# A change to a kernel

A Trainium2 kernel in raw Bass for eight cores. Each change is traced through the code before it is run; then its result is given, and at the end why.

## The inputs

From the reference program:

~~~python
D_MODEL = 1024
BATCH = 8
SEQ = 4096
DEPTH = 2
N_EVEN = (DEPTH + 1) // 2
N_ODD = DEPTH // 2
D_A = D_MODEL // 2
CONV_WIDTH = 31
CONV_PAD = CONV_WIDTH // 2
N_POOL = 4
POOL_WINDOWS = (2, 4, 8, 16)
D_B = D_MODEL // 2
G_POOL = D_B // N_POOL
N_FOURIER = 4
D_C = D_MODEL // 2
H_C = D_C // N_FOURIER
N_SGU = 4
D_D = D_MODEL // 2
H_D = D_D // N_SGU
CHUNK = 128
D_IN_EVEN = 2 * D_A + D_B
D_IN_ODD = D_C + 2 * D_D
D_MIX = D_A + D_B
D_FF = ((8 * D_MODEL // 3 + 255) // 256) * 256
EPS = 1e-6
kernel_name = "hybrid_conv_pool_fourier_sgu_encoder"
def setup_inputs(seed: int = 0) -> dict:
    key = jax.random.key(seed)
    ks = jax.random.split(key, 24)
    f32 = jnp.float32
    nrm = lambda k, shape, scale: jax.random.normal(k, shape, f32) * scale
    return {
        'x': jax.random.normal(ks[0], (BATCH, SEQ, D_MODEL), f32),
        'mix_norm_g': 1.0 + nrm(ks[1], (DEPTH, D_MODEL), 0.02),
        'ffn_norm_g': 1.0 + nrm(ks[2], (DEPTH, D_MODEL), 0.02),
        'ev_w_in': nrm(ks[3], (N_EVEN, D_MODEL, D_IN_EVEN), D_MODEL ** -0.5),
        'ev_conv_w': nrm(ks[4], (N_EVEN, CONV_WIDTH, D_A), CONV_WIDTH ** -0.5),
        'ev_conv_b': nrm(ks[5], (N_EVEN, D_A), 0.02),
        'ev_ln_g': 1.0 + nrm(ks[6], (N_EVEN, D_A), 0.02),
        'ev_ln_b': nrm(ks[7], (N_EVEN, D_A), 0.02),
        'ev_pool_w': nrm(ks[8], (N_EVEN, N_POOL, G_POOL, G_POOL), G_POOL ** -0.5),
        'ev_pool_scale': 1.0 + nrm(ks[9], (N_EVEN, N_POOL, G_POOL), 0.02),
        'ev_w_out': nrm(ks[10], (N_EVEN, D_MIX, D_MODEL), D_MIX ** -0.5),
        'od_w_in': nrm(ks[11], (N_ODD, D_MODEL, D_IN_ODD), D_MODEL ** -0.5),
        'od_fourier_w': nrm(ks[12], (N_ODD, N_FOURIER, H_C, H_C), H_C ** -0.5),
        'od_v_ln_g': 1.0 + nrm(ks[13], (N_ODD, N_SGU, H_D), 0.02),
        'od_v_ln_b': nrm(ks[14], (N_ODD, N_SGU, H_D), 0.02),
        'od_spatial_w': nrm(ks[15], (N_ODD, N_SGU, CHUNK, CHUNK), CHUNK ** -0.5),
        'od_spatial_b': 1.0 + nrm(ks[16], (N_ODD, N_SGU, CHUNK), 0.02),
        'od_w_out': nrm(ks[17], (N_ODD, D_MIX, D_MODEL), D_MIX ** -0.5),
        'ffn_w_gate': nrm(ks[18], (DEPTH, D_MODEL, D_FF), D_MODEL ** -0.5),
        'ffn_w_up': nrm(ks[19], (DEPTH, D_MODEL, D_FF), D_MODEL ** -0.5),
        'ffn_w_down': nrm(ks[20], (DEPTH, D_FF, D_MODEL), D_FF ** -0.5),
        'final_norm_g': 1.0 + nrm(ks[21], (D_MODEL,), 0.02),
    }
~~~

## The kernel

This version passes the check below. Parts that the changes do not touch are left out, as marked.

~~~python
import numpy as np
from contextlib import ExitStack
import concourse.bass as bass
import concourse.mybir as mybir
from concourse.bass_utils import run_bass_kernel_spmd
F32 = mybir.dt.float32
BF16 = mybir.dt.bfloat16
AF = mybir.ActivationFunctionType
ALU = mybir.AluOpType
S = 4096
D = 1024
DFF = 2816
NT = S // 128
NJ = DFF // 128
EPS = 1e-6
NSLOT = 4
class Eng:
    def __init__(self, es, nc, eng, name):
        self.e = eng
# ... lines 20 to 23 left out
    def wait(self, sem, val):
        k = id(sem)
        if self.seen.get(k, 0) >= val:
            return
        self.e.wait_ge(sem, val)
        self.seen[k] = val
# ... lines 30 to 43 left out
class K:
# ... lines 45 to 63 left out
    def take(self, key, lo, hi):
# ... lines 65 to 71 left out
        self.spans.append((lo, hi, d))
        return d
    def buf(self, name, off, shape, dt, n=None):
        sz = 2 if dt == BF16 else 4
        fs = int(np.prod(shape)) * sz
        self.uid += 1
        assert self.base + off + fs * (n or 1) <= self.end, name
        full = [128] + ([n] if n else []) + list(shape)
        t = self.nc.alloc_sbuf_tensor_at("%s_%d" % (name, self.uid), full, dt, offset=self.base + off,
                                          align_bytes=16)
        deps = []
        old = list(self.spans)
        for i in range(n or 1):
            lo, hi = off + i * fs, off + (i + 1) * fs
            d = Dep()
            d.key = (name, i)
            for (l, h, o) in old:
                if l < hi and lo < h:
                    o.dead = True
                    for ev in list(o.w.values()) + list(o.r.values()):
                        put(d.r, ev)
            self.spans.append((lo, hi, d))
            deps.append(d)
        return t, (deps if n else deps[0])
    def lazy(self, name, off, shape, dt, n, parts=None):
        fs = int(np.prod(shape)) * (2 if dt == BF16 else 4)
        self.uid += 1
        t = self.nc.alloc_sbuf_tensor_at("%s_%d" % (name, self.uid), [128, n] + list(shape), dt,
                                         offset=self.base + off, align_bytes=16)
        return t, Lazy(self, name, off, fs, parts)
    def split(self, d, n):
        out = []
        lo, hi = [(l, h) for (l, h, o) in self.spans if o is d][0]
        for i in range(n):
# ... lines 106 to 108 left out
            self.spans.append((lo, hi, x))
            out.append(x)
        return out
    def _pre(self, eng, reads, writes, addw=()):
        assert not any(d.dead for d in list(reads) + list(writes) + list(addw)), "bytes given away"
        for d in reads:
            for ev in d.w.values():
                eng.wait(*ev)
        for d in writes:
            for ev in list(d.w.values()) + list(d.r.values()):
                eng.wait(*ev)
        for d in addw:
            for ev in d.r.values():
                eng.wait(*ev)
    def _post(self, ev, reads, writes, addw=()):
# ... lines 124 to 130 left out
    def op(self, eng, fn, reads=(), writes=(), addw=()):
        self._pre(eng, reads, writes, addw)
        ev = eng.sig(fn(eng.e))
        self._post(ev, reads, writes, addw)
        return ev
    def mm(self, mms, reads=(), writes=(), addw=()):
# ... lines 137 to 139 left out
        for m in mms:
            o, l, r, st, sp = m[:5]
# ... lines 142 to 144 left out
            ins = self.nc.tensor.matmul(o, lhsT=l, rhs=r, start=st, stop=sp)
# ... lines 146 to 182 left out
KB = 1024
# ... lines 184 to 186 left out
def make_consts():
# ... lines 188 to 197 left out
    c["ident"] = np.eye(128, dtype=np.float32)
# ... lines 199 to 216 left out
IN_SHAPES = {
    "x": [NT, 128, D],
    "norm_g": [5, 128, D],
    "ev_w_in": [3, 8, 128, 512], "od_w_in": [3, 8, 128, 512],
    "ev_w_out": [8, 2, 128, 512], "od_w_out": [8, 2, 128, 512],
    "ffn_wgu": [2, NJ, 4, 128, 512],
    "ffn_wd": [2, NJ, 2, 128, 512],
# ... lines 224 to 232 left out
    "ident": [128, 128],
# ... lines 234 to 244 left out
def build():
    nc = bass.Bass("TRN2", target_bir_lowering=False)
    T = {n: nc.dram_tensor(n, s, F32, kind="ExternalInput").ap() for n, s in IN_SHAPES.items()}
    out = nc.dram_tensor("out", [NT, 128, D], F32, kind="ExternalOutput").ap()
    xres = nc.dram_tensor("xres", [NT, 128, D], F32, kind="Internal").ap()
    xr1 = nc.dram_tensor("xr1", [NT, 128, D], F32, kind="Internal").ap()
    xnat = nc.dram_tensor("xnat", [NT, 128, D], F32, kind="Internal").ap()
    hdr = nc.dram_tensor("hdr", [NT, 128, D], BF16, kind="Internal").ap()
    by_phase = lambda a: a.rearrange("(f t) (q p) d -> f p (t q) d", f=2, p=16)
    cdr = nc.dram_tensor("cdr", [S, 512], BF16, kind="Internal").ap()
    with ExitStack() as es:
# ... lines 256 to 267 left out
        k.op(pool, lambda e: e.memset(epsd[:], float(D * EPS)), writes=[d_epsd])
# ... lines 269 to 278 left out
        def load_gbc(idx, off, psum):
            t, d = k.buf("gbc", off, [D], F32)
            k.dma(sp, [(t[:], T["norm_g"][idx])], writes=[d])
# ... lines 282 to 285 left out
            return (o, wr), lambda: k.op(dve, lambda e: e.tensor_scalar(
                out=o, in0=t[:], scalar1=float(np.sqrt(D)), scalar2=None, op0=ALU.mult), reads=[d], writes=wr)
# ... lines 288 to 303 left out
        class Norm:
            def __init__(self, gbc, hb):
                self.gbc, self.d_gbc = gbc or (None, None)
                self.hb = hb
                self.st = {}
            def stat(self, t, ap, dep):
                s = rr("ss", 8)
                h, d_h = self.hb.next()
                self.st[t] = [s, ap, dep, h, d_h]
# ... lines 313 to 315 left out
            def scale(self, t):
                s, ap, dep, h, d_h = self.st[t]
# ... lines 318 to 320 left out
            def tr(self, t):
                h, d_h = self.st[t][3:]
                k.dma(sp, [(BIG[:, t, :, :], h)], reads=[d_h], writes=dB[t], transpose=True)
            def tr_pe(self, t, ident, d_ident, eng=1):
                h, d_h = self.st[t][3:]
                b = k.banks(2)
                pv = ps[:, b:b + 2, :].rearrange("p b (k q) -> p (b k) q", q=128)
                k.mm([(pv[:, kk, :], h[:, kk * 128:(kk + 1) * 128], ident[:], True, True) for kk in range(8)],
                     reads=[d_h, d_ident], writes=[psd[b], psd[b + 1]])
                evac(eng, BIG[:, t, :, :], pv, [psd[b], psd[b + 1]], dB[t])
            def store(self, t):
                h, d_h = self.st[t][3:]
                k.dma(sp, [(by_phase(hdr)[t // 16, t % 16], h)], reads=[d_h], addw=[d_hdr[t // 16]], own=d_h)
        def dma_runs(q, o, i, **kw):
            return k.dma(q, [(o.rearrange("p (b n) -> p b n", n=512), i.rearrange("b p n -> p b n"))], **kw)
        def h_tr(t):
            k.dma(sp, [(BIG[:, t, :, :], hdr[t])], reads=[d_hdr[t // 16]], writes=dB[t], transpose=True)
        def evac(which, o, i, reads, writes=(), addw=()):
# ... lines 339 to 342 left out
        def load_w_in(name, off):
            w, d = k.buf("w_in", off, [8, 512], BF16, 3)
            for i in range(3):
                k.dma(pool, [(w[:, i, :, :], T[name][i].rearrange("k p n -> p k n"))], writes=[d[i]])
            return w, d
        def load_w_out(name, off, after=()):
            w, d = k.buf("w_out", off, [D], BF16, 8)
            for i in (4, 6, 0, 2):
                dma_runs(pool, w[:, i:i + 2, :].rearrange("p k n -> p (k n)"),
                         T[name][i:i + 2].rearrange("k b p n -> (k b) p n"), reads=list(after), writes=d[i:i + 2])
            return w, d
        class Weights:
# ... lines 355 to 358 left out
            def fetch(self, upto):
                while self.n < min(upto, 4 * NJ):
                    s = self.n % NSLOT
                    dma_runs(pool, self.w[:, s].rearrange("p a b c -> p (a b c)"), T["ffn_wgu"][self.l, self.n % NJ],
                             writes=[self.d[s]])
                    self.n += 1
        class OutProj:
            def __init__(self, nrm, wo, d_wo, src, src_dep, dst, dst_dep, xr):
                self.nrm, self.wo, self.d_wo = nrm, wo, d_wo
                self.src, self.src_dep, self.dst, self.dst_dep = src, src_dep, dst, dst_dep
                self.xr = xr
                self.st = {}
            def load(self, t):
                x, d = self.xr.next()
                self.st[t] = [x, d, None]
                k.dma(sp, [(x, self.src(t))], reads=[self.src_dep[t]] if self.src_dep else [], writes=[d])
            def mm(self, t, part=None):
                if self.st[t][2] is None:
                    self.st[t][2] = k.banks(2)
                b = self.st[t][2]
# ... lines 379 to 381 left out
                for nh in range(2):
                    k.mm([(ps[:, b + nh, :], BIG[:, t, kk, :], self.wo[:, kk, nh * 512:(nh + 1) * 512], kk == 4, kk == 3,
                           [self.d_wo[kk]]) for kk in sel],
                         reads=[dB[t][0 if h else 1] for h in hs],
                         **({"addw": [psd[b + nh]]} if part == 1 else {"writes": [psd[b + nh]]}))
            def add(self, t):
                x, d, b = self.st[t]
# ... lines 389 to 391 left out
                self.nrm.stat(t, x, d)
        def ffn(l, W, op, nrm, gfin, xr, src, src_dep, bg=None, pre_down3=None, bgd=None, wdt=None, wd_at=None, pro=None, mid=None):
            last = nrm is None
            wd, d_wd = wdt or k.lazy("wd", 108 * KB, [D], BF16, NJ)
            gT, d_gT2 = k.lazy("gT", 64 * KB, [1024], BF16, NJ, 2)
            tmp, d_tmp = k.buf("tmp", 204 * KB, [512], F32)
            for c in range(4):
                st = {}
                def up(j, tg):
                    s = (c * NJ + j) % NSLOT
                    t0 = c * 8 + tg * 4
                    bl = []
                    for gu in range(2):
                        b = k.banks(1)
                        bl.append(b)
# ... lines 407 to 414 left out
                def s_load(i):
                    t = c * 8 + i
                    x, d = xr.next()
                    st[i] = [x, d, None]
# ... lines 419 to 421 left out
                def s_mm(i):
                    if st[i][2] is None:
                        st[i][2] = k.banks(2)
                    b = st[i][2]
                    if last and c * 8 + i == NT - 1:
                        for c0, c1, bb in last_cols(b):
                            k.mm([(ps[:, bb, 0:c1 - c0], gT[:, j, i * 128:(i + 1) * 128], wd[:, j, c0:c1],
                                   j == 0, j == NJ - 1, [d_gT2[j][i // 4], d_wd[j]]) for j in range(NJ)],
                                 writes=[psd[bb]])
                        return
                    if c == 0 and not last and i < 2:
                        if i == 1:
                            return
                        st[1][2] = k.banks(2)
                        for js in (range(6, NJ), range(6)):
                            for ii in range(2):
                                for nh in range(2):
                                    bb = st[ii][2] + nh
                                    k.mm([(ps[:, bb, :], gT[:, j, ii * 128:(ii + 1) * 128],
                                           wd[:, j, nh * 512:(nh + 1) * 512], j == 6, j == 5,
# ... lines 442 to 444 left out
                    for nh in range(2):
                        k.mm([(ps[:, b + nh, :], gT[:, j, i * 128:(i + 1) * 128], wd[:, j, nh * 512:(nh + 1) * 512],
                               j == 0, j == NJ - 1, [d_gT2[j][i // 4], d_wd[j]]) for j in range(NJ)],
                             writes=[psd[b + nh]])
                def s_add(i):
                    t = c * 8 + i
                    x, d, b = st[i]
# ... lines 452 to 455 left out
                    if not last:
                        k.dma(sp, [(by_phase(xnat)[t // 16, t % 16], x)], reads=[d], addw=[d_xnat[t // 16]], own=d)
                        nrm.stat(t, x, d)
                        nrm.scale(t)
# ... lines 460 to 507 left out
                order += [(j, tg) for j in range(4, NJ) for tg in range(2)]
                steps = {}
                if c < 3:
                    for n in range(8):
                        s = 3 + 2 * n if c == 0 else 1 + (5 * n) // 2
                        t = 8 * (c + 1) + n
                        for pr, (j, fn) in enumerate(((s + 2, op.nrm.scale), (s + 2, op.nrm.tr), (max(0, s - 2), op.load),
                                                      (s + 1, op.mm), (s + 1, op.add))):
                            steps.setdefault(j, []).append((pr, n, fn, t))
                for j, tg in order:
# ... lines 518 to 526 left out
                    W.fetch(c * NJ + j + 1 + NSLOT)
                    for _, _, fn, t in sorted(steps.get(j, []), key=lambda x: x[:2]):
                        fn(t)
                    for n in wd_at.get(j, []) if c == 0 else []:
                        dma_runs(pool, wd[:, n, :], T["ffn_wd"][l, n], writes=[d_wd[n]])
                    if bg is not None:
                        bg(c, j)
                    if j == NJ - 1:
# ... lines 535 to 537 left out
                for i in range(11):
                    if i >= 3 and not last:
                        nrm.store(c * 8 + i - 3)
# ... lines 541 to 548 left out
        xin, d_xin = k.buf("xin", 132 * KB, [D], F32, 4)
        xin2, d_xin2 = k.buf("xin2", 80 * KB, [D], F32, 4)
        ident, d_ident = k.buf("ident", sm0 + 160, [128], BF16)
# ... lines 552 to 557 left out
        k.dma(sp, [(xin[:, 0], T["x"][0])], writes=[d_xin[0]])
        grow, d_grow = k.buf("grow", 170 * KB, [D], F32)
        ones32, d_ones32 = k.buf("ones32", 174 * KB, [128], F32)
        k.op(dve, lambda e: e.memset(ones32[:], float(np.sqrt(D))), writes=[d_ones32])
        k.dma(sp, [(grow[0:1, :], T["norm_g"][0][0:1, :])], writes=[d_grow])
        w_in, d_w1 = k.buf("w_in", 108 * KB, [8, 512], BF16, 3)
        WP, WA, WG = 0, 1, 2
        d_w = [k.split(d, 2) for d in d_w1]
        def w_load(i, h):
            c0, c1 = 256 * h, 256 * h + 256
            k.dma(pool, [(w_in[:, i, :, c0:c1], T["ev_w_in"][i].rearrange("k p n -> p k n")[:, :, c0:c1])],
                  writes=[d_w[i][h]])
        def n_load(t):
            x, d = x_at(t)
            gate = [] if t < 8 else [d_w[WA][1]] if t < 10 else d_w[WP]
            k.dma(pool if t < 8 else sp, [(x, T["x"][t])], reads=gate, writes=[d])
        k.dma(pool, [(ident[:], T["ident"])], writes=[d_ident])
        for t in range(1, 4):
            n_load(t)
        w_load(WG, 0)
        k.op(act, lambda e: e.activation(out=silw[:, 0:2], in_=silw[:, 0:2], func=AF.Sigmoid), writes=[d_silw])
        def warmup(n):
            b = k.banks(1)
            k.mm([(ps[:, b, :], warm[:, 0:128], warm[:], True, True) for _ in range(n)], reads=[d_warm],
                 writes=[psd[b]])
        warmup(12)
# ... lines 584 to 586 left out
        hb3, hb2 = ring("hb", 148 * KB, [D], BF16, 3), ring("hb2", 98 * KB, [D], BF16, 2)
        nrm = Norm(gbc0, Ring(hb3.s + hb2.s))
# ... lines 589 to 599 left out
        U, d_U = k.lazy("U", 64 * KB, [64, 16, 8], BF16, 2)
        k.op(dve, lambda e: e.memset(onesr[:], 1.0), writes=[d_onesr])
        def late_consts(t):
            if t == 9:
                dma_runs(pool, wsh[:].rearrange("p a b -> p (a b)"), T["ev_conv"], writes=[d_wsh])
            if t == 12:
                k.dma(pool, [(maskf[:], T["mask"])], writes=[d_mask])
                k.dma(pool, [(brow[0:1, :], T["ev_conv_b"])], writes=[d_brow])
                k.dma(pool, [(pwT[:], T["ev_pool_wT"])], writes=[d_pwT])
                k.dma(act, [(evec[:], T["ev_vec"])], writes=[d_evec])
                for v in (0, 272):
                    k.op(pool, lambda e: e.memset(UT[:, :, :, v:v + 16], 0.0), addw=[x for d in d_UT for x in d])
        def n_stat(t):
            nrm.stat(t, *x_at(t))
# ... lines 614 to 619 left out
        def pq_out(tq, g, b, eng=0):
            hi = tq // 4
            evac(eng, BIG[:, 4 * tq:4 * tq + 4, 4 * hi + g, :], ps[:, b, :].rearrange("p (t q) -> p t q", t=4),
# ... lines 623 to 627 left out
        def ag(t):
            hf, p = divmod(t, 16)
            bl = []
            for w in (WG, WA):
                b = k.banks(1)
                bl.append(b)
# ... lines 634 to 648 left out
        def gate(t, h):
            b = half_mm(WG, t, h)
# ... lines 651 to 654 left out
        def val(t, h):
            b = half_mm(WA, t, h)
            s = sgs[t, h]
            k.op(dve, lambda e: e.tensor_tensor(out=U[:, 0, 32 * h:32 * h + 32, t, :],
                                                in0=sgh[:, s, :].rearrange("q (g c) -> q g c", c=8),
                                                in1=ps[:, b, 0:256].rearrange("q (g c) -> q g c", c=8), op=ALU.mult),
                 reads=[d_sgh[s], psd[b]], addw=[d_U[0]])
# ... lines 662 to 665 left out
        def tt(o, a, b_, op, reads, writes=(), addw=()):
            k.op(dve, lambda e: e.tensor_tensor(out=o, in0=a, in1=b_, op=op), reads=reads, writes=writes, addw=addw)
        def pool_units(f, bufs, edge, d_edge, sub, d_sub, left):
# ... lines 669 to 677 left out
            for sl in range(2):
                q0 = 64 * sl
                for g in range(4):
# ... lines 681 to 686 left out
                        tt(S0[:, 0:15, ja:jb], X(0, 15, g, qa, qb), X(1, 16, g, qa, qb), ALU.add, dX(0, 16),
                           writes=[dS0])
                        n = 64 - ja + (1 if sl == 0 else 0)
                        tt(S0[:, 15, ja:ja + n], X(15, 16, g, qa, qa + n).rearrange("p o q -> p (o q)"),
                           X(0, 1, g, qa + 1, qa + 1 + n).rearrange("p o q -> p (o q)"), ALU.add, dX(0, 16), addw=[dS0])
                        if sl == 1:
                            if f == 0:
                                r0 = BIG[:, 16:32, 4 + g, 0]
                                rd = [dB[16 + o][1] for o in range(7)]
                                tt(S0[:, 0:6, 65], r0[:, 0:6], r0[:, 1:7], ALU.add, rd, addw=[dS0])
                                tt(S0[:, 15:16, 64], X(15, 16, g, 127, 128).rearrange("p o q -> p (o q)"), r0[:, 0:1],
                                   ALU.add, rd + dX(15, 16), addw=[dS0])
                            else:
                                k.op(dve, lambda e: e.memset(S0[:, 0:15, 65:66], 0.0), addw=[dS0])
                                k.op(dve, lambda e: e.tensor_copy(out=S0[:, 15, 64:65], in_=X(15, 16, g, 127, 128)
                                                                  .rearrange("p o q -> p (o q)")),
                                     reads=dX(15, 16), addw=[dS0])
                        if col is not None:
                            k.op(dve, lambda e: e.memset(S0[:, 0:(15 if col == 0 else 8), 0:1], 0.0), addw=[dS0])
                            x0 = X(0, 1, g, q0, q0 + 1).rearrange("p o q -> p (o q)")
                            if col == 0:
                                k.op(dve, lambda e: e.tensor_copy(out=S0[:, 15, 0:1], in_=x0), reads=dX(0, 1),
                                     addw=[dS0])
                            else:
                                h, d_h = col
                                tt(S0[:, 8:15, 0], h[:, 0:7], h[:, 1:8], ALU.add, [d_h], addw=[dS0])
                                tt(S0[:, 15, 0:1], h[:, 7:8], x0, ALU.add, [d_h] + dX(0, 1), addw=[dS0])
                    units.append(first)
                    cur, nxt = (S0, dS0), (S1, dS1)
                    sh = 2
                    while sh < w:
                        def level(cur=cur, nxt=nxt, sh=sh):
                            (a, da), (b_, db) = cur, nxt
                            tt(b_[:, 0:16 - sh, :], a[:, 0:16 - sh, :], a[:, sh:16, :], ALU.add, [da], writes=[db])
                            tt(b_[:, 16 - sh:16, 0:65], a[:, 16 - sh:16, 0:65], a[:, 0:sh, 1:66], ALU.add, [da],
                               addw=[db])
                        units.append(level)
                        cur, nxt = nxt, cur
                        sh *= 2
                    def final(sl=sl, q0=q0, g=g, w=w, half=half, cur=cur):
                        S, dS = cur
                        out_ = lambda o0, o1, qa, qb: BIG[:, 16 * f + o0:16 * f + o1, 4 + g, qa:qb]
                        wr = lambda o0, o1: [dB[16 * f + o][1] for o in range(o0, o1)]
                        def fin(o0, o1, s_ap):
                            k.op(dve, lambda e: e.scalar_tensor_tensor(
                                out=out_(o0, o1, q0, q0 + 64), in0=s_ap, scalar=1.0 / w, in1=X(o0, o1, g, q0, q0 + 64),
                                op0=ALU.mult, op1=ALU.subtract), reads=[dS] + dX(o0, o1), addw=wr(o0, o1))
                        e0, e1, qe, rc = (0, half, 0, edge[:, g, 0, 0:half]) if f == 0 else \
                            (17 - half, 16, 127, edge[:, g, 1, 0:half - 1])
                        on = sl == f and e1 > e0
                        if on:
                            sp_ = S[:, 16 - half:16, 0] if f == 0 else S[:, 17 - w:16 - half, 64]
                            n = e1 - e0
                            tt(sub[:, 0:n], sp_, rc, ALU.mult, [dS, d_edge], writes=[d_sub])
                            tt(sub[:, 0:n], sub[:, 0:n], BIG[:, 16 * f + e0:16 * f + e1, 4 * hi + g, qe], ALU.subtract,
                               dX(e0, e1), writes=[d_sub])
                        fin(half, 16, S[:, 0:16 - half, 1:65])
                        fin(0, half, S[:, 16 - half:16, 0:64])
                        if on:
                            k.op(dve, lambda e: e.tensor_copy(out=BIG[:, 16 * f + e0:16 * f + e1, 4 + g, qe],
                                                              in_=sub[:, 0:n]), reads=[d_sub], writes=wr(e0, e1))
                    units.append(final)
            return units
        def ptmp(off):
            S, d = k.buf("psum_w", off, [16, 66], F32, 2)
            ed, d_ed = k.buf("pedge", off + 8448, [4, 2, 8], F32)
# ... lines 753 to 786 stand in the diff
        val(3, 0)
        n_stat(5)
        gate(0, 1)
        gate(1, 1)
        nrm.tr_pe(4, ident, d_ident, 0)
        nrm.scale(5)
        gate(2, 1)
        gate(3, 1)
        n_stat(6)
        gate(4, 0)
        val(4, 0)
        nrm.tr_pe(5, ident, d_ident, 1)
        n_load(8)
        n_load(9)
        for t in range(4):
            val(t, 1)
        nrm.scale(6)
        n_stat(7)
        gate(4, 1)
        nrm.tr_pe(6, ident, d_ident, 0)
        val(4, 1)
        nrm.scale(7)
        ag(5)
        nrm.tr_pe(7, ident, d_ident, 1)
        ni = [8]
        def norm_step():
            i = ni[0]
            ni[0] += 1
            if 10 <= i + 2 < NT:
                n_load(i + 2)
            if 8 <= i - 3 < NT:
                nrm.tr(i - 3)
            if 8 <= i - 1 < NT:
                nrm.scale(i - 1)
            if i < NT:
                n_stat(i)
        norm_step()
        ag(6)
        norm_step()
        pq(0)
        norm_step()
        norm_step()
        units = []
        for t in range(7, NT):
            while ni[0] < min(t + 6, NT + 3):
                norm_step()
            ag(t)
            late_consts(t)
            if 16 <= t < 24:
                u_tr(0, t - 16)
            if t % 4 == 3 and 7 <= t < 24:
                pq(t // 4)
            if t == 16:
                bufs, ed, d_ed, su, d_su = ptmp(158 * KB)
                units = pool_units(0, bufs, ed, d_ed, su, d_su, lambda sl, g: 0 if sl == 0 else None)
                for g in range(4):
                    k.op(dve, lambda e: e.tensor_copy(out=hx[:, g, :], in_=BIG[:, 8:16, g, 127]),
                         reads=[dB[o][0] for o in range(8, 16)], addw=[d_hx])
            if 17 <= t < 30:
                for fn in units[:2]:
                    fn()
                units = units[2:]
        for i in range(8):
            u_tr(1, i)
        W01, d_W01 = k.buf("Wc", 96 * KB, [4, 48, 8], BF16, 2)
        k.nb = 8
        pq(6)
# ... lines 854 to 871 left out
        def conv(i, blk):
# ... lines 873 to 876 left out
            for gl in range(4):
                for dq in range(3):
                    c0 = 15 + dq + 128 * blk
                    mms.append((ps[:, b, gl * 128:(gl + 1) * 128], UT[:, i // 2, 4 * (i % 2) + gl, c0:c0 + 128],
# ... lines 881 to 928 left out
        def ln_silu(n):
            t0, t1 = groups[n]
            if n < LN_PE:
                b = k.banks(2)
                for t in range(t0, t1):
                    v, d_v = lnv[t]
                    k.mm([(ps[:, b + t - t0, c * 128:(c + 1) * 128], v[:, c * 128:(c + 1) * 128], ident[:], True, True)
                          for c in range(4)], reads=[d_v, d_ident], writes=[psd[b + t - t0]])
# ... lines 937 to 941 left out
            for c in range(4):
                k.op(act, lambda e: e.activation(out=BIG[:, t0:t1, c, :], in_=BIG[:, t0:t1, c, :], func=AF.Silu,
                                                 scale=evec[:, 0, c:c + 1], bias=evec[:, 1, c:c + 1]),
                     reads=[d_evec], writes=[dB[t][0] for t in range(t0, t1)])
        def wfold(g):
            b = k.banks(2)
            for nh in range(2):
                k.mm([(ps[:, b + nh, :], pwT[:, g, :], wo[:, 4 + g, nh * 512:(nh + 1) * 512], True, True)],
                     reads=[d_pwT, d_wo[4 + g]], writes=[psd[b + nh]])
            for nh in range(2):
                evac(nh, wo[:, 4 + g, nh * 512:(nh + 1) * 512], ps[:, b + nh, :], [psd[b + nh]],
                     **({"writes": [d_wo[4 + g]]} if nh == 0 else {"addw": [d_wo[4 + g]]}))
        z0, d_z0 = k.buf("z0", 64 * KB, [512], F32, 16)
        z1, d_z1 = k.buf("z1", 120 * KB, [512], F32, 16)
        z, d_z = [z0, z1], [d_z0, d_z1]
        k.op(act, lambda e: e.activation(out=silw[:, 0:2], in_=silw[:, 0:2], func=AF.Silu), writes=[d_silw])
        wo, d_wo = load_w_out("ev_w_out", 152 * KB, d_UT[6] + d_UT[7])
        gbc1, gscale1 = load_gbc(1, 116 * KB, False)
        wgen(2)
        for i in range(12):
            conv(i, 0)
            conv(i, 1)
            wgen(i + 3)
            if i == 7:
                gscale1()
            if i >= 8:
                wfold(i - 8)
        Wf = Weights(0, 168 * KB)
        xr3, d_xr3 = k.buf("xr", 184 * KB, [D], F32, 3)
        slots = [(xr3[:, i], d_xr3[i]) for i in range(3)]
        xr = Ring(slots)
        xpro = Ring(list(slots))
        nrm1 = Norm(gbc1, None)
        op = OutProj(nrm1, wo, d_wo, lambda t: T["x"][t], None, xres, d_xres, xpro)
        for t in range(3):
            op.load(t)
        conv(12, 0)
        wgen(15)
        vnl = ring("vn", 104 * KB, [512], BF16, 4)
        vn = vnl
        for i in range(13, 16):
            conv(i, 0)
        ln_stat(0)
        conv(12, 1)
        ln_norm(0)
        ln_stat(1)
        conv(13, 1)
        conv(14, 1)
        conv(15, 1)
        ln_norm(1)
        vnh = ring("vnh", 196 * KB, [512], BF16, 4)
        vn = Ring(vnl.s[2 * 0:] + vnh.s)
        vn.n = vnl.n
        vt31, d_vt31 = k.buf("vn31", sm + 256, [512], BF16)
        vn31 = (vt31[:], d_vt31)
        nrm1.hb = ring("hbp", 96 * KB, [D], BF16, 4)
        def prologue(op, npre, loaded, feed, pre0=0, lead=0):
            for t in range(loaded or 0):
                x, d = op.xr.next()
                op.st[t] = [x, d, None]
            for t in range(loaded or 0, min(len(op.xr.s), 8) if loaded is not None else 0):
                op.load(t)
            feed(-2)
            for t in range(pre0, npre):
                op.mm(t, 0)
            for t in range(lead):
                op.mm(t, 0)
# ... lines 1009 to 1015 stand in the diff
                late = npre and i % 2
                if 2 <= i < 7 and not late:
                    op.nrm.tr_pe(i - 2, ident, d_ident, 0)
                op.add(i)
                if 2 <= i < 7 and late:
                    op.nrm.tr_pe(i - 2, ident, d_ident, 1)
                if i:
                    scale(i - 1)
                feed(i)
            def pro(j, after):
                if after:
                    return
                if j == 0:
                    scale(7)
                if j < 3:
                    op.nrm.tr_pe(5 + j, ident, d_ident, 0)
                if j == 3:
                    feed(99)
                    op.xr = xr
            return pro
        def feed0(i):
            if i == -2:
                op.mm(0, 0)
# ... lines 1039 to 1046 stand in the diff
                ln_norm(2)
                ln_stat(3)
            if i in (0, 3):
# ... lines 1050 to 1055 stand in the diff
                ln_silu(3)
            if i == 99:
                k.nb = 6
                gps = ps[:, 6:8, :].rearrange("p b n -> p (b n)")
                k.op(dve, lambda e: e.tensor_copy(out=gps, in_=gbc1[0]), reads=gbc1[1], writes=[psd[6], psd[7]])
                nrm1.gbc, nrm1.d_gbc = gps, [psd[6], psd[7]]
                nrm1.hb = hbr
        pro = prologue(op, 2, None, feed0, 1)
        hbr = ring("hb", 196 * KB, [D], BF16, 2)
        vn = vnl
        nrm2 = Norm(None, hbr)
        w1 = {}
        def pre1():
            w1["w"], w1["d"] = load_w_in("od_w_in", 160 * KB)
        pu = []
        def pool_next(n):
            for _ in range(n):
                if pu:
                    pu.pop(0)()
        def mid0(c, j):
            if c:
                return
            if j >= 11:
                pool_next(1)
            if j in (4, 6, 8, 10):
                ln_silu(2 + j // 2)
                ln_stat(6 + j // 2, 0)
        def bg0(c, j):
            if c == 2 and 3 <= j < 19:
                h_tr(j - 3)
            if c:
                return
            if j == 4:
                bufs, ed, d_ed, su, d_su = ptmp(108 * KB)
                h2, d_h2 = k.buf("hx2", 117 * KB, [4, 8], BF16)
                for g in range(4):
                    k.op(dve, lambda e: e.tensor_copy(out=h2[:, g, :], in_=BIG[:, 24:32, 4 + g, 63]),
                         reads=[dB[16 + o][1] for o in range(8, 16)], addw=[d_h2])
                pu.extend(pool_units(1, bufs, ed, d_ed, su, d_su,
                                     lambda sl, g: (hx[:, g, :], d_hx) if sl == 0 else (h2[:, g, :], d_h2)))
            if j in (5, 7, 9, 10) or j >= 11:
                pool_next(1 if j < 11 else 2)
            for n in range(4):
                if j == 2 * n + 2:
                    ln_norm(4 + n)
                if j == 2 * n + 5:
                    ln_norm(8 + n)
                if j == 2 * n + 1:
                    ln_stat(4 + n)
                if j == 2 * n + 4:
                    ln_stat(8 + n, 1)
            if j == 10:
                (nrm2.gbc, nrm2.d_gbc), w1["g"] = load_gbc(2, 200 * KB, False)
            if j == 14:
                w1["g"]()
        wd_at = {19: list(range(6))}
        for n in range(6, NJ):
            wd_at.setdefault(6 + (2 * (n - 6)) // 3, []).append(n)
        def bgd0(c, i):
            if c == 0:
                for t in range(16 + 3 * (i - 1), min(19 + 3 * (i - 1), NT)):
                    if t >= 16:
                        vn_tr(t)
                if i >= 5 and i % 2 == 1 and i < 9:
                    ln_silu(8 + (i - 5) // 2)
                if i >= 9:
                    ln_silu(8 + i - 7)
        ffn(0, Wf, op, nrm2, None, xr, xres, d_xres, bg0, pre1, bgd=bgd0, wd_at=wd_at, pro=pro, mid=mid0)
# ... lines 1124 to 1151 left out
        def od_consts(i):
            if i == 10:
                k.dma(pool, [(cs128[:], T["cs128"])], writes=[d_cs])
                k.dma(pool, [(fw[:], T["od_fourier_w"])], writes=[d_fw])
                k.dma(pool, [(f32m[:], T["f32m"])], writes=[d_f32])
            if i == 13:
                k.dma(pool, [(swT[:], T["od_spatial_wT"])], writes=[d_swT])
                k.dma(pool, [(sel8[0:8, :], T["sel8"])], writes=[d_sel8])
                k.dma(pool, [(sb8[0:8, :], T["od_spatial_b"])], writes=[d_sb8])
                k.dma(pool, [(blT[0:8, :], T["od_vln_b"])], writes=[d_blT])
                k.dma(act, [(vln[:], T["od_vln"])], writes=[d_vln])
# ... lines 1163 to 1188 left out
        def od_map():
# ... lines 1190 to 1192 left out
            sbt.append((t_, d_))
# ... lines 1194 to 1253 left out
        def ev2(o, i, reads, writes=(), addw=()):
# ... lines 1255 to 1265 left out
        def f_mix(h, bs=range(0, 32, 2)):
            for b0 in bs:
                b = k.banks(1)
                mms = []
                for i in range(2):
# ... lines 1271 to 1274 left out
                    mms.append((o, A[:, fr, :], m3[:, h, 0:2, :], True, one))
                    if not one:
                        mms.append((o, A[:, 16 + fr, :], m3[:, h, 2:4, :] if f < 16 else m3[:, h, 4:6, :], False, True))
                k.mm(mms, reads=d_A + [d_m3], writes=[psd[b]])
                ev2(Y[:, b0 // 2], ps[:, b, :].rearrange("p (b d) -> p b d", b=2), [psd[b]], [d_Y[b0 // 2]])
        def f_gcs(h):
            for b0 in range(0, 32, 4):
                b = k.banks(1)
                mms = []
                for i in range(4):
                    y = Y[:, (b0 + i) // 2, i % 2, :]
                    mms.append((ps[:, b, i * 128:(i + 1) * 128], y[:, 0:128], gcs[:, 0, b0 + i, :], True, False))
                    mms.append((ps[:, b, i * 128:(i + 1) * 128], y[:, 128:256], gcs[:, 1, b0 + i, :], False, True))
                k.mm(mms, reads=[d_Y[b0 // 2], d_Y[b0 // 2 + 1], d_gcs], writes=[psd[b]])
                ov = BIG[:, :, h, :].rearrange("d t (a b) -> d t a b", b=32)[:, :, :, b0:b0 + 4]
                ev2(ov, ps[:, b, :].rearrange("d (b t a) -> d t a b", b=4, a=4), [psd[b]],
                    addw=[dB[t][0] for t in range(NT)])
        def f_first(n):
            if n < 4:
                f_s1(0, range(8 * n, 8 * n + 8, 4))
            else:
                f_mix(0, range(8 * (n - 4), 8 * (n - 4) + 8, 2))
        def f_gcs_part(h, b0):
            b = k.banks(1)
            mms = []
            for i in range(4):
                y = Y[:, (b0 + i) // 2, i % 2, :]
                mms.append((ps[:, b, i * 128:(i + 1) * 128], y[:, 0:128], gcs[:, 0, b0 + i, :], True, False))
                mms.append((ps[:, b, i * 128:(i + 1) * 128], y[:, 128:256], gcs[:, 1, b0 + i, :], False, True))
            k.mm(mms, reads=[d_Y[b0 // 2], d_Y[b0 // 2 + 1], d_gcs], writes=[psd[b]])
            ov = BIG[:, :, h, :].rearrange("d t (a b) -> d t a b", b=32)[:, :, :, b0:b0 + 4]
            ev2(ov, ps[:, b, :].rearrange("d (b t a) -> d t a b", b=4, a=4), [psd[b]],
                addw=[dB[t][0] for t in range(NT)])
        sv_next = [0]
        def sv_upto(n):
            while sv_next[0] < n:
                sv(sv_next[0])
                sv_next[0] += 1
        for i in range(8):
            c_proj(i)
            h_tr(16 + i)
            od_consts(i + 8)
        for i in range(NT):
            if i == 3:
                od_setup()
            if i < 8:
                c_proj(8 + i)
                h_tr(24 + i)
            elif i < 16:
                c_proj(2 * i)
                c_proj(2 * i + 1)
            if i == 15:
                k.dma(sp, [(ctm[:].rearrange("p g c -> p (g c)"), cdr.rearrange("(p g) c -> p (g c)", g=32))],
                      reads=[d_cdr], writes=[d_ctm])
                A, d_A1 = k.buf("A", 160 * KB, [32, 128], BF16)
                d_A = k.split(d_A1, 8)
                Y, d_Y = k.buf("Y", 144 * KB, [2, 256], BF16, 16)
            if i in (16, 18):
                dma_runs(pool, gcs[:, (i - 16) // 2].rearrange("p a b -> p (a b)"), T["gcs"][(i - 16) // 2],
                         **{"writes" if i == 16 else "addw": [d_gcs]})
            u_quarter(i // 4, i % 4)
            v_proj(i)
            if i == 4:
                od_map()
            if i >= 1:
                v_stat(i - 1)
                v_rs1(i - 1)
            if i > 4:
                sv_upto(min(i - 2, 2 * i - 8))
            if i >= 20 and i % 2 == 0:
                f_first((i - 20) // 2)
            if i >= 1:
                v_nmr(i - 1)
            if i >= 2:
# ... lines 1349 to 1354 stand in the diff
        sv_upto(NT - 2)
        f_first(7)
        v_norm(NT - 1)
        sv_upto(NT - 1)
        f_s1(1)
        for n in range(8):
# ... lines 1361 to 1369 stand in the diff
                f_s1(h + 1)
            f_gcs(h)
            if h < 3:
                f_mix(h + 1, range(0, 12, 2))
# ... lines 1374 to 1383 stand in the diff
                    k.dma(sp, [(xpt[:, i], xnat[i])], reads=[d_xnat[0]], writes=[d_xpt[i]])
        Wf = Weights(1, 152 * KB)
        xr3, d_xr3 = k.buf("xr", 184 * KB, [D], F32, 3)
        slots = [(xr3[:, i], d_xr3[i]) for i in range(3)]
        xr = Ring(slots)
        xpro = Ring([(xpt[:, i], d_xpt[i]) for i in range(4)] + slots)
        hbp = ring("hbp", 88 * KB, [D], BF16, 4)
        op = OutProj(Norm(gbc3, hbp), wo, d_wo, lambda t: xnat[t], [d_xnat[t // 16] for t in range(NT)], xr1, d_xr1,
                     xpro)
        def feed1(i):
            if i in (0, 3):
                Wf.fetch(2 + 2 * (i // 3))
            if i == 99:
                op.nrm.hb = hbr
        pro = prologue(op, 0, 4, feed1, lead=1)
        hbr = ring("hb", 196 * KB, [D], BF16, 2)
        gfin, gsf = load_gbc(4, 200 * KB, False)
        def bg1(c, j):
            if c == 0 and j == 14:
                gsf()
        ffn(1, Wf, op, None, gfin, xr, xr1, d_xr1, bg1, wdt=wdt,
            wd_at={3 + i: [j] for i, j in enumerate(list(range(10)) + list(range(18, NJ)))}, pro=pro)
        k.barrier()
    return nc
def _rep(v, n=128):
    return np.ascontiguousarray(np.broadcast_to(np.asarray(v, np.float32).reshape(1, -1), (n, v.size)))
def prep_inputs(inputs):
    f = lambda a: np.ascontiguousarray(np.asarray(a, dtype=np.float32))
    g = {}
    mg, fg, fin = f(inputs["mix_norm_g"]), f(inputs["ffn_norm_g"]), f(inputs["final_norm_g"])
    g["norm_g"] = np.stack([_rep(mg[0]), _rep(fg[0]), _rep(mg[1]), _rep(fg[1]), _rep(fin)], axis=0)
    def win(w, order):
        v = f(w)[0].reshape(8, 128, 3, 512)[:, :, order]
        return np.ascontiguousarray(v.transpose(2, 0, 1, 3))
    g["ev_w_in"] = win(inputs["ev_w_in"], [2, 0, 1])
    g["od_w_in"] = win(inputs["od_w_in"], [0, 1, 2])
    for n in ("ev_w_out", "od_w_out"):
        g[n] = np.ascontiguousarray(f(inputs[n])[0].reshape(8, 128, 2, 512).transpose(0, 2, 1, 3))
    wg = f(inputs["ffn_w_gate"]).reshape(2, 8, 128, NJ, 128)
    wu = f(inputs["ffn_w_up"]).reshape(2, 8, 128, NJ, 128)
    gu = np.stack([wg, wu], axis=0).transpose(1, 4, 3, 0, 2, 5).reshape(2, NJ, 128, 4, 512)
    g["ffn_wgu"] = np.ascontiguousarray(gu.transpose(0, 1, 3, 2, 4))
    g["ffn_wd"] = np.ascontiguousarray(f(inputs["ffn_w_down"]).reshape(2, NJ, 128, 2, 512).transpose(0, 1, 3, 2, 4))
    cw = f(inputs["ev_conv_w"])[0]
    pad = np.zeros((31 + 64, 512), np.float32)
    pad[32:63] = cw
    p, c, gg, dq, o = np.ix_(np.arange(16), np.arange(8), np.arange(64), np.arange(3), np.arange(16))
    g["ev_conv"] = runs(pad[16 * (dq - 1) + p - o + 15 + 32, 8 * gg + c].reshape(128, 64 * 48))
    g["ev_conv_b"] = f(inputs["ev_conv_b"])[0].reshape(1, 512)
    vecs = np.stack([f(inputs["ev_ln_g"])[0], f(inputs["ev_ln_b"])[0], f(inputs["ev_pool_scale"])[0].reshape(512)])
    g["ev_vec"] = np.ascontiguousarray(vecs.reshape(3, 4, 128).transpose(2, 0, 1))
    g["ev_pool_wT"] = np.ascontiguousarray(f(inputs["ev_pool_w"])[0].transpose(2, 0, 1))
    g["od_fourier_w"] = np.ascontiguousarray(f(inputs["od_fourier_w"])[0].transpose(1, 0, 2))
    g["od_vln"] = np.ascontiguousarray(f(inputs["od_v_ln_g"])[0].reshape(4, 128).T)
    vb = f(inputs["od_v_ln_b"])[0].reshape(4, 128)
    g["od_vln_b"] = np.stack([vb, np.ones_like(vb)], axis=1).reshape(8, 128)
    sw = f(inputs["od_spatial_w"])[0]
    g["od_spatial_wT"] = np.ascontiguousarray(sw.transpose(2, 0, 1))
    sb = np.zeros((4, 2, 4, 128), np.float32)
    for h in range(4):
        sb[h, 1, h] = f(inputs["od_spatial_b"])[0][h]
    g["od_spatial_b"] = sb.reshape(8, 512)
    g.update(make_consts())
    return g
_NC_CACHE = {}
def kernel(**inputs):
    x = np.asarray(inputs["x"], dtype=np.float32)
# ... lines 1451 to 1455 left out
    for b in range(8):
        m = dict(shared)
        m["x"] = np.ascontiguousarray(x[b].reshape(2, 128, 16, D).transpose(0, 2, 1, 3)).reshape(NT, 128, D)
        in_maps.append(m)
    res = run_bass_kernel_spmd(nc, in_maps, core_ids=list(range(8)))
    outs = [np.asarray(r["out"], dtype=np.float32).reshape(S, D) for r in res.results]
    return np.stack(outs, axis=0)
~~~

## The check

Each version is built for the chip and then run in the instruction-level simulator with its race detector on. The run must end, and the outputs must be finite and agree with the reference within bounds. A version can fail by a data race, a semaphore race, a deadlock, NaN or inf, wrong values, a read of memory that it has not written, or a refusal by the build. The simulator fills memory that was never written with NaN and refuses most reads of bytes that still belong to an earlier tile. The race detector takes semaphore waits and drains, with what follows from them, as order. Queue order serves between TensorE's matmuls and transposes, except in the row-tile case below; on another engine it does not order a compute instruction's write after an earlier compute instruction's read, whatever the distance. It also counts as data races, when nothing orders them, two engines on one PSUM bank and 32-partition quadrant, reads included; two matmuls from different row tiles of one tiling mode into one bank and quadrant; and two Pool instructions in which different Q7 cores both read or both write the same 16 partitions, the cores being counted from each operand's start partition. A wait on an engine's compute instruction covers its earlier compute instructions. Most reads of SBUF or PSUM bytes last written under another tensor's name are refused, padding included.

## Change 1, to the kernel above

~~~diff
--- before.py
+++ after.py
@@ -753,34 +753,35 @@
             su, d_su = k.buf("psub", off + 8704, [8], F32)
             k.dma(sp, [(ed[:], T["pedge"])], writes=[d_ed])
             return [(S[:, 0], d[0]), (S[:, 1], d[1])], ed, d_ed, su, d_su
-        def tr_in(t):
+        def tr_in(t, eng):
             nrm.scale(t)
-            nrm.tr_pe(t, ident, d_ident, t % 2)
+            nrm.tr_pe(t, ident, d_ident, eng)
+        warmup(6)
         n_stat(0)
         w_load(WA, 0)
         n_stat(1)
-        tr_in(0)
-        warmup(3)
+        tr_in(0, 0)
+        warmup(7)
+        n_stat(2)
+        n_stat(3)
+        w_load(WG, 1)
+        tr_in(1, 0)
+        warmup(5)
         n_load(4)
-        n_stat(2)
-        tr_in(1)
-        warmup(3)
-        w_load(WG, 1)
-        n_stat(3)
+        w_load(WA, 1)
         n_load(5)
-        w_load(WA, 1)
         n_load(6)
         n_load(7)
         w_load(WP, 0)
         w_load(WP, 1)
         gate(0, 0)
         gate(1, 0)
-        tr_in(2)
-        tr_in(3)
+        tr_in(2, 0)
+        tr_in(3, 1)
+        val(0, 0)
+        val(1, 0)
         gate(2, 0)
         n_stat(4)
-        val(0, 0)
-        val(1, 0)
         gate(3, 0)
         nrm.scale(4)
         val(2, 0)
@@ -1009,7 +1010,7 @@
             feed(-1)
             def scale(t):
                 op.nrm.scale(t)
-                if t + len(op.xr.s) < 8:
+                if t + len(op.xr.s) < 8 and t + len(op.xr.s) not in op.st:
                     op.load(t + len(op.xr.s))
             for i in range(8):
                 op.mm(i, 1 if i < max(npre, lead) else None)
@@ -1039,8 +1040,9 @@
                 ln_silu(0)
                 ln_stat(2)
                 xpt, d_xpt = k.buf("xp", 108 * KB, [D], F32, 2)
-                for n in range(2):
-                    xpro.s.append((xpt[:, n], d_xpt[n]))
+                xpz, d_xpz = k.buf("xpz", 68 * KB, [D], F32, 1)
+                xpro.s.extend([(xpt[:, n], d_xpt[n]) for n in range(2)] + [(xpz[:, 0], d_xpz[0])])
+                for n in range(3):
                     op.load(3 + n)
             if i == -1:
                 ln_silu(1)
@@ -1050,6 +1052,10 @@
                 Wf.fetch(2 + 2 * (i // 3))
             if i == 0:
                 ln_norm(3)
+                xpz, d_xpz = k.buf("xpz", 72 * KB, [D], F32, 2)
+                for n in range(2):
+                    xpro.s.append((xpz[:, n], d_xpz[n]))
+                    op.load(6 + n)
             if i == 1:
                 ln_silu(2)
             if i == 3:
@@ -1349,6 +1355,7 @@
                 v_norm(i - 2)
         v_stat(NT - 1)
         v_rs1(NT - 1)
+        wo, d_wo = load_w_out("od_w_out", 168 * KB)
         f_first(6)
         v_norm(NT - 2)
         v_nmr(NT - 1)
@@ -1361,9 +1368,11 @@
             f_gcs_part(0, 4 * n)
             if n == 3:
                 sv_upto(NT)
+                wdt = k.lazy("wd", 108 * KB, [D], BF16, NJ)
+                for j in range(10, 18):
+                    dma_runs(pool, wdt[0][:, j, :], T["ffn_wd"][1, j], writes=[wdt[1][j]])
         gbc3, gscale3 = load_gbc(3, 202 * KB, True)
         f_mix(1)
-        wo, d_wo = load_w_out("od_w_out", 168 * KB)
         k.nb = 6
         for h in range(1, 4):
             if h < 3:
@@ -1374,10 +1383,6 @@
                 if h == 1:
                     gscale3()
                 f_mix(h + 1, range(12, 32, 2))
-            if h == 1:
-                wdt = k.lazy("wd", 108 * KB, [D], BF16, NJ)
-                for j in range(10, 18):
-                    dma_runs(pool, wdt[0][:, j, :], T["ffn_wd"][1, j], writes=[wdt[1][j]])
             if h == 2:
                 xpt, d_xpt = k.buf("xp", 72 * KB, [D], F32, 4)
                 for i in range(4):
~~~

### Trace

1. Hunks in order.
 - Hunk 1: `tr_in` takes `eng`. The `warmup`, `n_stat`, `n_load`, `w_load`, `tr_in` and `val` calls are reordered. It touches PSUM banks from `k.banks`, the `hb` ring and the `sgh` slots.
 - Hunk 2: `scale` in the prologue loads only if the tile is not in `op.st`.
 - Hunk 3: `feed0(-2)` adds `xpz`, 1 x 4 KiB at 68 KB, and loads tiles 3, 4, 5.
 - Hunk 4: `feed0(0)` adds a second `xpz`, 2 x 4 KiB at 72 KB, and loads tiles 6, 7.
 - Hunks 5 and 6: the `od_w_out` load (168..184 KB) moves to just after the NT loop.
 - Hunks 6 and 7: `wdt` and its loads j = 10..17 (128..144 KB) move to n == 3.

2. Hunk 1, order. Is any tile transposed before its statistics? `n_stat(0)`, `n_stat(1)`, `tr_in(0, 0)`, `n_stat(2)`, `n_stat(3)`, `tr_in(1, 0)`, then `tr_in(2, 0)`, `tr_in(3, 1)`: every `tr_in(t)` follows `n_stat(t)`. The hb ring has 3 + 2 = 5 slots. Tiles 0..3 take slots 0..3 and `n_stat(4)` takes slot 4, so no handle is lost. Tile 5 takes slot 0 after `tr_in(0)`.

3. Hunk 1, weights and gates. The `w_load` order is still WG0, WA0, WG1, WA1, WP0, WP1, before `gate(0, 0)`. `n_load(4)` precedes `n_stat(4)`. `val(0, 0)` and `val(1, 0)` now precede `gate(2, 0)`, but follow gates 0 and 1, which bind `sgs[t, h]`. Reading the slots sooner only frees them sooner. The `warmup` matmuls write a bank through `writes=[psd[b]]`, so `_pre` waits for earlier readers, and TensorE writes stay in queue order. `eng` only selects the evacuating engine, 0 or 1, both used before. Closed.

4. Hunks 2 to 4, ring indices. `xpro` starts with 3 slots, used by loads 0..2. At feed -2 it has 3 + 2 + 1 = 6 slots, and loads 3, 4, 5 follow. At feed 0 it grows to 7 and then to 8, one slot before each of loads 6, 7. The `Ring.next` body is left out. With a running index the loads take 3, 4, 5, then 6, 7, which is also the growth pattern used before for slots 3 and 4. The first `scale` comes at i = 1 with length 8, and `0 + 8 < 8` is false, so nothing is loaded twice. In the second prologue length is 7: tiles 4..6 are loaded up front, `scale(0)` loads 7 and it is not in `op.st`.

5. Are the new bytes free? `z0` is at 64 KB with 2 KiB tiles, so 68..72 is z0 tiles 2, 3 and 72..80 is tiles 4..7. The group table is left out, but `ln_silu` uses `k.banks(2)` per early group and four groups must supply eight prologue tiles, which gives two each. `ln_norm(1)` is issued before the prologue, so tiles 2, 3 are finished at feed -2. `ln_norm(2)` comes at feed -1 and `ln_norm(3)` just before the second `k.buf`. The new deps inherit their events through `put(d.r, ev)`.

6. Does `gT` take the bytes back too soon? `gT` tile j lies at 64 + 2j KB. Tile 5's x (68..72) meets gT 2, 3, and its last use is `scale(5)` at i = 6, before `ffn`. Tile 7's x (76..80) meets gT 6, 7, and its last use is `scale(7)` at `pro(0)`. Closed by that line.

7. Semaphores of the new loads. `buf` sets `d.key = (name, i)`. The first call `k.buf("xpz", 68 * KB, [D], F32, 1)` gives ("xpz", 0). The second, `k.buf("xpz", 72 * KB, [D], F32, 2)`, gives ("xpz", 0) and ("xpz", 1). Tile 5's slot and tile 6's slot therefore have one key while both are live. The body of `k.dma` is left out; the `own=d` and `own=d_h` arguments on stores into shared DRAM deps indicate that a transfer's completion semaphore follows a slot's key.

8. Does anything order load(6) after load(5)? Load(5) goes out on SP at feed -2. Load(6) goes out on SP at feed 0. Its destination deps carry z0 tiles 4, 5 events (and older tenants of those bytes), not slot 68..72. The work between, `op.add(0)`, `op.add` stores and `ln_norm(3)`, waits for load(0) and z tiles, not load(5). The consumer `op.add(5)` comes at i = 5, later than both. So both can be in flight. The Trainium skill's DMA page states that completion is not FIFO per issuing engine, and that two DMAs in flight sharing one semaphore let a wait for the first be met by the second's increments. With base v the wait for tile 5 is v + 16, and load(6) adds to the same count. Only a wait inside `k.dma` for the key's previous count would serialise them, and no printed line shows one.

9. Does the rest of the passing code share keys this way? "xr", "w_in" and "w_out" recur in different phases, with byte overlap or many consumer waits between. `gcs` sends two DMAs on one dep, but its readers wait for the dep with both. The `xpz` pair differs: two live slots, with a wait for the earlier one alone.

10. `od_w_out` at 168 KB. `od_w_in` is 3 x 8 KiB at 160..184, and `A` takes 160..168 at i = 15. Blocks 1 and 2 are the remaining u and v weights, used through i = 31. A tensor allocated over 168..184 within the loop would have killed them, so only those weights hold these bytes. The load comes after `u_quarter(7, 3)` and `v_proj(31)`, and inherits their reads. The bodies of `sv` and `v_norm` are left out; their projections are already issued.

11. `wdt` j = 10..17 occupy 128..144 KB. `Y` is 144..160 and `A` 160..168, untouched. Between n == 3 and the old point run `f_gcs_part`, `load_gbc`, `f_mix`, `f_s1`, `f_gcs` and `gscale3`. The Fourier routines run again for h = 2, 3 after the old point, so their common operands cannot lie in these bytes; gbc3 is at 202 KB. `sv_upto(NT)` precedes the new call. Only waits on earlier events are added, so no cycle forms. Closed.

12. Weighing. Byte lifetimes, indices and PSUM order close. What stays open is the repeated key ("xpz", 0): two unordered SP loads behind one semaphore, with `op.add(5)` waiting only for the first. An unseen guard in `k.dma` would make it pass. On the printed lines the first failure expected is a semaphore race at load(5)/load(6).

Verdict before the run: it fails with a semaphore race (chance of passing: 45 in 100).

### Result

The version failed with a semaphore race.

~~~text
SemaphoreRace: DVE (I-3399) waits for semaphore $180 ds76 >= 16, which can be met by SP (I-3077) (incremented it to 16) and also by SP (I-3168) (incremented it to 32): on hardware the wait may pass after either.
~~~

## Trying a fix

Steps 7 and 8 found it: ds76 ($180) is likely the semaphore of key ("xpz", 0), SP I-3077 load(5), SP I-3168 load(6), and DVE I-3399 the add of tile 5, waiting for 16. A distinct name for the second buffer separates the counts.

~~~diff
--- before.py
+++ after.py
@@ -1053,5 +1053,5 @@
             if i == 0:
                 ln_norm(3)
-                xpz, d_xpz = k.buf("xpz", 72 * KB, [D], F32, 2)
+                xpz, d_xpz = k.buf("xpy", 72 * KB, [D], F32, 2)
                 for n in range(2):
                     xpro.s.append((xpz[:, n], d_xpz[n]))
~~~

With "xpy" as its name, the buffer at 72 KB gets the keys ("xpy", 0) and ("xpy", 1), so load(6) no longer adds to the count that the add of tile 5 waits for. Offsets, tile order and inherited events stay. The patch likely needs one more DMA semaphore, and the limit on them is not printed. The moved "w_out" and "wd" loads reuse keys of the first layer, whose loads were consumed long before. A hidden second fault remains the main risk. Chance of passing: 85 in 100.

The patched version passed the check.

The pass confirms that a separate name for the buffer at 72 KB removes the reported race; with it went the doubt about one more DMA semaphore. The patch cures the fault and gives up nothing of the change: offsets, loads and order stay. The tie from key to semaphore rested on left-out lines; the patch changes nothing but the name, so its pass supports that tie. The moved "w_out" and "wd" loads passed with it, not tested alone. The patched version was not run on a chip.

## Why change 1 failed

The message states the rule, and the Trainium skill's DMA page gives it too: two DMAs in flight on one semaphore can meet the earlier wait before its data has landed; the page's advice is one semaphore per in-flight slot.

Before the change no "xpz" buffer existed: the prologue's five slots came from "xr" and "xp", and no two of them had both the same name and the same index.

A chip could be harmed as well: the add could read part of tile 5's buffer before it lands, although load(5) starts much earlier. Not run.

The trace in hindsight. The forecast was right, by the right cause. Steps 7 and 8 decided it, and they hold. The message's counts match step 8 with v = 0, and the result settles the doubt about an unseen guard in `k.dma`: none ordered this pair.

Step 4 guessed at the left-out `Ring.next`, step 5 at the left-out group table, step 7 at the body of `k.dma`, and step 10 at the bodies of `sv` and `v_norm`. The patched version keeps the same ring growth, byte offsets and moved weight loads, so it supports the closings of steps 4, 5, 10 and 11 as far as the check goes.

To carry over. When a change allocates a second buffer under a name still in use, and the name and index choose the DMA semaphore, check whether loads into both slots can be in flight while a reader waits for the earlier count only.
